# A change to a kernel

A Trainium2 kernel in Tile for eight cores. Each change is traced through the code before it is run; then its result is given, and at the end why.

## The inputs

From the reference program:

~~~python
D_MODEL = 1024
BATCH = 1
SEQ = 256
DEPTH = 2
ROPE_THETA = 10000.0
NORM_EPS = 1e-6
Q_BLOCK = 128
A_HEADS = 8
A_NOPE = 64
A_ROPE = 32
A_KV_RANK = 128
A_V_DIM = 64
A_SCALE = (A_NOPE + A_ROPE) ** -0.5
IDX_HEADS = 8
IDX_DIM = 64
TOPK_MAX = 256
B_HEADS = 4
B_QK_DIM = 64
B_V_DIM = 2 * B_QK_DIM
C_HEADS = 16
C_GROUPS = 4
C_HPG = C_HEADS // C_GROUPS
C_DIM = 64
CMP_LEN = 32
CMP_STRIDE = 16
CMP_HIDDEN = 128
SEL_BLOCK = 64
SEL_TOPN = 16
WINDOW = 512
C_Q_BLOCK = 16
D_FF = -(-8 * D_MODEL // (3 * 256)) * 256
EVEN_SPLITS = [A_HEADS * A_NOPE, A_HEADS * A_ROPE, A_KV_RANK, A_ROPE, IDX_HEADS * IDX_DIM, IDX_DIM, IDX_HEADS,
               B_HEADS * 2 * B_QK_DIM, B_HEADS * 2 * B_QK_DIM, B_HEADS * B_V_DIM]
EVEN_IN = sum(EVEN_SPLITS)
ODD_SPLITS = [C_HEADS * C_DIM] + [C_GROUPS * C_DIM] * 6 + [C_HEADS * 3]
ODD_IN = sum(ODD_SPLITS)
kernel_name = 'hybrid_dsa_diff_nsa_trunk'
_drawn_inputs = setup_float32
def setup_float32(seed: int = 0) -> dict:
    key = jax.random.key(0)
    k = jax.random.split(key, 19)
    n_even = (DEPTH + 1) // 2
    n_odd = DEPTH // 2
    out_gain = (2 * DEPTH) ** -0.5
    return {
        'x': jax.random.normal(k[0], (BATCH, SEQ, D_MODEL), jnp.float32),
        'norm_mix': _gain(k[1], (DEPTH, D_MODEL)),
        'norm_ffn': _gain(k[2], (DEPTH, D_MODEL)),
        'norm_final': _gain(k[3], (D_MODEL,)),
        'ev_w_in': _w(k[4], (n_even, D_MODEL, EVEN_IN), D_MODEL),
        'ev_kv_gain': _gain(k[5], (n_even, A_KV_RANK)),
        'ev_w_uk': _w(k[6], (n_even, A_HEADS, A_NOPE, A_KV_RANK), A_KV_RANK),
        'ev_w_uv': _w(k[7], (n_even, A_HEADS, A_KV_RANK, A_V_DIM), A_KV_RANK),
        'ev_lambda': 0.1 * jax.random.normal(k[8], (n_even, 4, B_QK_DIM), jnp.float32),
        'ev_subln': _gain(k[9], (n_even, B_V_DIM)),
        'ev_w_out': _w(k[10], (n_even, D_MODEL, D_MODEL), D_MODEL, out_gain),
        'od_w_in': _w(k[11], (n_odd, D_MODEL, ODD_IN), D_MODEL),
        'od_cmp_pe': 0.1 * jax.random.normal(k[12], (n_odd, 2, CMP_LEN, C_DIM), jnp.float32),
        'od_cmp_w1': _w(k[13], (n_odd, 2, CMP_LEN * C_DIM, CMP_HIDDEN), CMP_LEN * C_DIM),
        'od_cmp_w2': _w(k[14], (n_odd, 2, CMP_HIDDEN, C_DIM), CMP_HIDDEN),
        'od_w_out': _w(k[15], (n_odd, D_MODEL, D_MODEL), D_MODEL, out_gain),
        'ffn_w_gate': _w(k[16], (DEPTH, D_MODEL, D_FF), D_MODEL),
        'ffn_w_up': _w(k[17], (DEPTH, D_MODEL, D_FF), D_MODEL),
        'ffn_w_down': _w(k[18], (DEPTH, D_FF, D_MODEL), D_FF, out_gain),
    }
def setup_float32(seed=0):
    import zlib
    import numpy as np
    out = dict(_drawn_inputs(seed))
    spreads = {}
    factors = {'norm_mix': 3.728,
     'norm_ffn': 4.942,
     'norm_final': 9.046,
     'ev_kv_gain': 8.0,
     'ev_subln': 8.0,
     'od_cmp_pe': 14.114}
    for name, (base, spread) in spreads.items():
        noise = np.random.default_rng([zlib.crc32(name.encode()), seed]).standard_normal(out[name].shape)
        drawn = base * np.exp(spread * noise) if base else spread * noise
        out[name] = __import__('jax').numpy.asarray(drawn.astype(out[name].dtype))
    for name, factor in factors.items():
        out[name] = (out[name] * factor).astype(out[name].dtype)
    return out
def setup_inputs():
    return {k: jnp.asarray(v).astype(jnp.bfloat16) for k, v in setup_float32(0).items()}
~~~

## The kernel

This version passes the check below. Parts that the changes do not touch are left out, as marked.

~~~python
import math
import ml_dtypes
import numpy as np
from concourse import bass, mybir
from concourse.masks import make_identity
F32 = mybir.dt.float32
BF = mybir.dt.bfloat16
ALU = mybir.AluOpType
ACTF = mybir.ActivationFunctionType
AX = mybir.AxisListType
G8 = [list(range(8))]
HALF = (0, 1)
NEG = -1.0e30
# ... lines 14 to 24 left out
def _rope_tab(d):
    inv = (10000.0 ** (-np.arange(0, d, 2, dtype=np.float32) / np.float32(d))).astype(np.float32)
    ang = (np.arange(256, dtype=np.float32)[:, None] * inv[None, :]).astype(np.float32)
    c, s = np.cos(ang), np.sin(ang)
    return np.concatenate([c, c, -s, s], axis=1).astype(np.float32)
def _tables():
    bf = ml_dtypes.bfloat16
    p = np.arange(128)
    r64, r32 = _rope_tab(64), _rope_tab(32)
    rt = np.concatenate([r64, r32], 1).reshape(2, 128, 192).transpose(1, 0, 2).reshape(128, 384)
    esel = (p[:, None] % 32 == np.arange(32)[None, :]).astype(np.float32)
    esel4 = (p[:, None] % 32 == p[None, :] % 32).astype(np.float32)
    iwm = np.zeros((128, 2, 8), np.float32)
    for r in range(2):
        iwm[p, r, 2 * (p // 32) + r] = 1.0
    valid = ((np.arange(2)[None, :] * 128 + p[:, None]) >= 31).astype(np.float32)
    g64 = (p[:, None] // 64 == np.arange(2)[None, :]).astype(np.float32)
    eselg = (g64[:, :, None] * esel[:, None, :]).reshape(128, 64)
    esel4 = esel4 * g64[:, 1:2]
# ... lines 44 to 51 stand in the diff
    cmt[:15] = np.where(ok, 0.0, NEG)
    cmq = np.zeros((128, 2, 16), np.float32)
    cmq[:, :, :15] = cmt[:15].reshape(15, 2, 128).transpose(2, 1, 0)
# ... lines 55 to 66 stand in the diff
        _body(tc, ins, outs)
def _body(tc, ins, outs):
    nc = tc.nc
    out = outs[0]
    V, S, G, PE, SY = nc.vector, nc.scalar, nc.gpsimd, nc.tensor, nc.sync
    static, sbf, percore, percorebf = _tables()
    d_static = nc.inline_tensor(static, name="t_static")
    d_sbf = nc.inline_tensor(sbf, name="t_sbf")
    d_pc = nc.inline_tensor(percore, name="t_percore")
    d_pcb = nc.inline_tensor(percorebf, name="t_percorebf")
    with tc.sbuf_pool(name="sb", bufs=1) as pool, \
            tc.psum_pool(name="pmm", bufs=4) as pmm, \
            tc.psum_pool(name="ptr", bufs=2) as ptr, \
            tc.psum_pool(name="pacc", bufs=2) as pacc:
        cnt = [0]
        def sb(shape, dt, name, tag=None, bufs=1):
            if tag is None:
                return pool.tile(shape, dt, name=name)
            return pool.tile(shape, dt, name=name, tag=tag, bufs=bufs)
        def ps_of(p, tag):
            def f(shape, name, dt=F32):
                cnt[0] += 1
                return p.tile(shape, dt, name=f"{name}{cnt[0]}", tag=tag)
            return f
        pm, pt, pa = ps_of(pmm, "mm"), ps_of(ptr, "tr"), ps_of(pacc, "acc")
        def mm(o, l, r, start=True, stop=True):
            PE.matmul(o, l, r, start=start, stop=stop, skip_group_check=True)
        def exchange(dsts, srcs, **how):
            with tc.collective(replica_groups=G8, shared_outs=[d for d in dsts], sems=len(dsts)) as cc:
                incs = []
                for d, f, sem in zip(dsts, srcs, cc.sems):
                    incs.append(cc.remote_dma_broadcast_einops(d, f(), remote_sem=sem, **how))
# ... lines 99 to 102 left out
        ppid = PE.partition_id()
        hoff = (ppid % 2) * 128
        spid = S.partition_id()
        S.preload_act_table(ACTF.Exp)
        x_own = sb([64, 1024], BF, "x_own")
        x_tok = sb([128, 2, 1024], BF, "x_tok")
        xr = ins["x"][0].rearrange("(t p) f -> p t f", p=128)
        gl = sb([40, 128], BF, "gl")
        wev = ins["ev_w_in"][0].rearrange("(k p) n -> p k n", p=128)
        wX = sb([128, 8, 584], BF, "wX")
        SY.dma_start(out=x_tok[:, 0, :], in_=xr[:, 0, :])
        S.dma_start(out=x_own[0:32, :], in_=ins["x"][0, bass.ds(spid * 32, 32), :])
        SY.dma_start(out=gl[0:16, :], in_=ins["norm_mix"].rearrange("l (k p) -> (l k) p", p=128))
        SY.dma_start(out=x_tok[:, 1, :], in_=xr[:, 1, :])
        for i in range(2):
            SY.dma_start(out=wX[:, 4 * i:4 * i + 4, :], in_=wev[:, 4 * i:4 * i + 4, 928:1512])
        S.dma_start(out=x_own[32:64, :], in_=ins["x"][0, bass.ds(spid * 32, 32), :])
        SY.dma_start(out=gl[16:32, :], in_=ins["norm_ffn"].rearrange("l (k p) -> (l k) p", p=128))
        SY.dma_start(out=gl[32:40, :], in_=ins["norm_final"].rearrange("(k p) -> k p", p=128))
        tab = sb([128, 626], F32, "tab")
        SY.dma_start(out=tab[:], in_=d_static[:, :])
        pid = SY.partition_id()
# ... lines 125 to 131 stand in the diff
        SY.dma_start(out=wq[:, :, 64:96], in_=wev[:, :, bass.ds(pid * 32 + 512, 32)])
        wK = sb([128, 8, 160], BF, "wK")
        SY.dma_start(out=wK[:], in_=wev[:, :, 768:928])
        wukb = sb([64, 128], BF, "wukb")
        SY.dma_start(out=wukb[:], in_=ins["ev_w_uk"][0, bass.ds(pid, 1)].rearrange("h d c -> (h d) c"))
        kvg = sb([32, 128], BF, "kvg")
        SY.dma_start(out=kvg[:], in_=ins["ev_kv_gain"][0:1, :].to_broadcast([32, 128]))
        wB = sb([128, 8, 384], BF, "wB")
        for i, o in enumerate((1512, 2024, 2536)):
            SY.dma_start(out=wB[:, :, i * 128:(i + 1) * 128], in_=wev[:, :, bass.ds(hb * 128 + o, 128)])
        sbt = sb([128, 672], BF, "sbt")
        SY.dma_start(out=sbt[:], in_=d_sbf[:, :])
        slg = sb([128, 128], BF, "slg")
# ... lines 145 to 150 stand in the diff
            SY.dma_start(out=wg, in_=ins["ffn_w_gate"][l].rearrange("(k p) n -> p k n", p=128))
            SY.dma_start(out=wu, in_=ins["ffn_w_up"][l].rearrange("(k p) n -> p k n", p=128))
            wd = sb([128, 3, 1024], BF, f"wd{l}")
            def load_down():
                SY.dma_start(out=wd[:, 0:2, :], in_=ins["ffn_w_down"][l, 0:256, :].rearrange("(k p) n -> p k n", p=128))
                SY.dma_start(out=wd[0:96, 2, :], in_=ins["ffn_w_down"][l, 256:352, :])
            return wg, wu, wd, load_down
        idb = sb([128, 128], BF, "idb")
        make_identity(nc, idb[:])
        idf = sb([128, 128], F32, "idf")
        make_identity(nc, idf[:])
        mhalf = sb([128, 4], F32, "mhalf")
        G.memset(mhalf[:], -0.5)
        onesb = sb([128, 1], BF, "onesb")
        G.memset(onesb[:], 1.0)
# ... lines 166 to 168 left out
        sendR = sb([32, 8, 32], F32, "sendR")
# ... lines 170 to 173 left out
        for u in range(4):
            G.tensor_copy(ka[64:128, u, :], idb[64:128, 64 + u:65 + u].to_broadcast([64, 256]))
        for h in range(2):
            G.tensor_copy(kca[64:128, h, :], idb[64:128, 96 + h:97 + h].to_broadcast([64, 15]))
        sendK = sb([128, 64], F32, "sendK")
        V.memset(sendK[:], 0.0)
        va = sb([128, 2, 2, 65], BF, "va")
        V.memset(va[:, :, :, 64:65], 1.0)
        vcg = sb([15, 65], BF, "vcg")
        V.memset(vcg[:, 64:65], 1.0)
        ropet = tab[:, 0:384].rearrange("p (t c) -> p t c", t=2)
        cos64, sin64 = ropet[:, :, 0:64], ropet[:, :, 64:128]
        cos32, sin32 = ropet[:, :, 128:160], ropet[:, :, 160:192]
        esel = tab[:, 384:416]
        iwm = tab[:, 416:432].rearrange("p (r h) -> p r h", r=2)
# ... lines 189 to 200 stand in the diff
                mm(pw[:], zw[:, 0:128], zw[:])
        def rsqrt_col(dst, ss, n, eng=V):
            shp = list(dst.shape)
            tmp = pool.tile([128, shp[1]], F32, name=f"rs{cnt[0]}")
            cnt[0] += 1
            eng.tensor_scalar(tmp[0:shp[0]], ss, 1.0 / n, EPS, ALU.mult, ALU.add)
            G.tensor_tensor(dst, tmp[0:shp[0]], mhalf[0:shp[0], 0:shp[1]], ALU.pow)
        def rope_parts(u, v, src, c, s, h, eng):
            eng.tensor_tensor(u, src, c, ALU.mult)
            eng.tensor_tensor(v[:, :, 0:h], src[:, :, h:2 * h], s[:, :, 0:h], ALU.mult)
            eng.tensor_tensor(v[:, :, h:2 * h], src[:, :, 0:h], s[:, :, h:2 * h], ALU.mult)
        v4 = lambda a, n=4: a.rearrange("p (w d) -> p w d", w=n)
        warm(6)
        pgT = pa([128, 40], "pgT", BF)
        PE.transpose(pgT[:, 0:16], gl[0:16, :], idb[0:16, 0:16])
        gT = sb([128, 40], F32, "gT")
        V.tensor_copy(gT[:, 0:16], pgT[:, 0:16])
        junk = sb([128, 1024], BF, "junk")
        ssx = sb([128, 3], F32, "ssx")
        rx = sb([128, 3], F32, "rx")
        pxo = pa([128, 8, 32], "pxo", BF)
        for k in range(8):
            PE.transpose(pxo[:, k, :], x_own[0:32, k * 128:(k + 1) * 128], idb[0:32, 0:32])
        xof = sb([128, 8, 32], F32, "xof")
        xoh = sb([128, 8, 2, 32], BF, "xoh")
        for t in range(2):
            S.activation(junk[:], x_tok[:, t, :], ACTF.Square, accum_out=ssx[:, t:t + 1])
        V.tensor_tensor(xof[:], pxo[:], gT[:, 0:8].unsqueeze(2).to_broadcast([128, 8, 32]), ALU.mult)
        V.tensor_copy(xoh[:, :, 0, :], xof[:])
        V.tensor_tensor(xoh[:, :, 1, :], xof[:], xoh[:, :, 0, :], ALU.subtract)
        xohf = xoh[:].rearrange("p k a q -> p k (a q)")
        xhi = sb([128, 8, 256], BF, "xhi")
        xlo = sb([128, 8, 256], BF, "xlo")
        pxs = [pm([128, 2, 256], "px", BF) for _ in range(4)]
        for t in range(2):
            for k in range(8):
                PE.transpose(pxs[k % 4][:, k // 4, t * 128:(t + 1) * 128], x_tok[:, t, k * 128:(k + 1) * 128], idb[:])
        for k in range(8):
            px = pxs[k % 4][:, k // 4, :]
            S.activation(xhi[:, k, :], px, ACTF.Copy, scale=gT[:, k:k + 1])
            V.scalar_tensor_tensor(xlo[:, k, :], px, gT[:, k:k + 1], xhi[:, k, :], ALU.mult, ALU.subtract)
        S.activation(junk[0:64], x_own[:], ACTF.Square, accum_out=ssx[0:64, 2:3])
        rsqrt_col(rx[:, 0:2], ssx[:, 0:2], 1024.0, G)
        rsqrt_col(rx[0:64, 2:3], ssx[0:64, 2:3], 1024.0, G)
        warm(5)
        pIQ = pa([128, 336], "pIQ")
        pIK = [pa([128, 64], "pIK"), pt([128, 64], "pIK")]
        pw = pt([128, 512], "pw")
        def iq_part(ks):
            for k in ks:
                for g in range(2):
                    n = 328 if g else 256
                    mm(pIQ[g * 64:g * 64 + 64, 0:n], xohf[:, k, :], wX[:, k, g * 256:g * 256 + n], start=(k == 0), stop=(k == 7))
        def ik_part(ks):
            for k in ks:
                for t in range(2):
                    mm(pIK[t][:], xhi[:, k, t * 128:(t + 1) * 128], wX[:, k, 512:576], start=(k == 0), stop=False)
                    mm(pIK[t][:], xlo[:, k, t * 128:(t + 1) * 128], wX[:, k, 512:576], start=False, stop=(k == 7))
                mm(pw[:, 0:256], zw[:, 0:128], zw[:, 0:256])
        iq_part(range(0, 4))
        ik_part(range(0, 4))
        iq_part(range(4, 8))
        ik_part(range(4, 8))
        uq = sb([128, 256], F32, "uq")
        vq = sb([128, 256], F32, "vq")
        rope_parts(v4(uq[:]), v4(vq[:]), v4(pIQ[:, 0:256]), co64.unsqueeze(1).to_broadcast([128, 4, 64]),
                   so64.unsqueeze(1).to_broadcast([128, 4, 64]), 32, V)
        yiw = sb([128, 8], F32, "yiw")
        G.memset(yiw[0:64], 0.0)
        yk = sb([128, 2, 64], F32, "yk")
        uk = sb([128, 2, 64], F32, "uk")
        vk = sb([128, 2, 64], F32, "vk")
        vk2 = sb([128, 2, 2, 64], F32, "vk2")
# ... lines 274 to 284 stand in the diff
        V.tensor_tensor(vk2[:], vk[:].unsqueeze(2).to_broadcast([128, 2, 2, 64]), uk[:].unsqueeze(2).to_broadcast([128, 2, 2, 64]),
                        ALU.add)
# ... lines 287 to 308 stand in the diff
        rel = sb([128, 2, 256], F32, "rel")
# ... lines 310 to 401 stand in the diff
            n1 = cc.remote_dma_broadcast_einops(recvK[:], sendK[:], remote_sem=cc.sems[1], **AG)
# ... lines 403 to 453 stand in the diff
            mm(ps[:], qbT[m * 64:(m + 1) * 64, :], kbT[m * 64:(m + 1) * 64, :], start=True, stop=False)
            mm(ps[:], idb[:], cbh, start=False, stop=True)
            sB.append(ps)
        denB, mxB, nmB, rB = (sb([128, 2], F32, n) for n in ("denB", "mxB", "nmB", "rB"))
        pB = [sb([128, 256], F32, f"pB{m}") for m in range(2)]
# ... lines 459 to 536 stand in the diff
            for k in ks:
                if eng is V:
                    V.tensor_scalar(w[:, k, :], w[:, k, :], gT[:, gcol + k:gcol + k + 1], None, ALU.mult)
                else:
                    G.tensor_scalar(w[:, k, :], w[:, k, :], gT[:, gcol + k:gcol + k + 1], 1.0, ALU.mult, ALU.mult)
        oaAll = sb([128, 8, 128], BF, "oaAll")
        obAll = sb([128, 8, 128], BF, "obAll")
        exchange([oaAll[:], obAll[:]], [lambda: oaT[:].rearrange("p a f -> p (a f)"), lambda: obT[:]], **AG)
        pg2 = pt([128, 40], "pg2", BF)
        PE.transpose(pg2[:], gl[:], idb[0:40, 0:40])
        S.copy(gT[:, 16:40], pg2[:, 16:40])
        pxr = pt([128, 256], "pxr", BF)
        for t in range(2):
            PE.transpose(pxr[:, t * 128:(t + 1) * 128], xoc[:, t, :], idb[:])
        xo = sb([128, 256], F32, "xo")
        S.copy(xo[:], pxr[:])
# ... lines 553 to 555 left out
        fold(ffw0[1], 16, G, range(4, 8))
        def share(name, part):
            xa = [sb([128, 8, 128], BF, f"{name}a{t}", f"xa{t}", 2) for t in HALF]
            xf = [sb([128, 128], F32, f"{name}{t}") for t in HALF]
            def src(t):
                def f():
                    ps, res = part(t)
                    xb = sb([128, 128], BF, f"{name}b{t}")
                    V.tensor_tensor(xb[:], ps, res, ALU.add)
                    V.tensor_tensor(xf[t][:], ps, res, ALU.add)
                    return xb[:]
                return f
            exchange([a[:] for a in xa], [src(t) for t in HALF], **AG)
            return xf, xa
        def squares(name, xa, t):
            sq = sb([128, 8, 128], BF, f"{name}sq{t}", "sq", 2)
            V.tensor_tensor(sq[:, 0:5], xa[t][:, 0:5], xa[t][:, 0:5], ALU.mult)
            S.activation(sq[:, 5:8], xa[t][:, 5:8], ACTF.Square)
            return sq
        def row_rstd(name, sq, t):
            ps = pt([128, 1], f"{name}ss")
            for k in range(8):
                mm(ps[:], sq[:, k, :], onesb[:], start=(k == 0), stop=(k == 7))
            r = sb([128, 1], F32, f"{name}r{t}")
            rsqrt_col(r[:], ps[:], 1024.0)
            return r
        def ffn(l, xa, w, xres, fill, loads):
            wg, wu, wd = w[0:3]
            loads()
            sq = [squares(f"f{l}", xa, t) for t in HALF]
            pg, pu, r = [], [], []
            def up(t, ww, name):
                ps = pm([128, 352], name)
                for k in range(8):
                    mm(ps[:], xa[t][:, k, :], ww[:, k, :], start=(k == 0), stop=(k == 7))
                return ps
            acts = [sb([128, 352], BF, f"a{l}{t}", "aa", 2) for t in HALF]
            actT = [sb([128, 3, 128], BF, f"actT{l}{t}", f"actT{t}") for t in HALF]
            def act(t):
                sg = sb([128, 352], F32, f"sg{l}{t}", "sg", 2)
                S.activation(sg[:], pg[t][:], ACTF.Silu, scale=r[t][:])
                V.scalar_tensor_tensor(acts[t][:], pu[t][:], r[t][:], sg[:], ALU.mult, ALU.mult)
            def tr(t):
                pT = pt([128, 3, 128], "pactT", BF)
                for i, (o, n) in enumerate(FCH):
                    PE.transpose(pT[0:n, i, :], acts[t][:, o:o + n], idb[:])
                V.tensor_copy(actT[t][:, 0:2, :], pT[:, 0:2, :])
                S.copy(actT[t][0:96, 2, :], pT[0:96, 2, :])
            pd = [sb([128, 8, 128], BF, f"pd{l}{t}", f"pd{t}") for t in HALF]
            def down(t):
                for n4 in range(2):
                    ps = pm([128, 4, 128], "pdn")
                    for n in range(4):
                        for i, (o, sz) in enumerate(FCH):
                            mm(ps[:, n, :], wd[0:sz, i, (n4 * 4 + n) * 128:(n4 * 4 + n + 1) * 128], actT[t][0:sz, i, :],
                               start=(i == 0), stop=(i == 2))
                    (S.copy if n4 else V.tensor_copy)(pd[t][:, n4 * 4:n4 * 4 + 4, :], ps[:])
                return pd[t][:]
            pg.append(up(0, wg, "pg"))
            r.append(row_rstd(f"f{l}", sq[0], 0))
            pu.append(up(0, wu, "pu"))
            act(0)
            pg.append(up(1, wg, "pg"))
            r.append(row_rstd(f"f{l}", sq[1], 1))
            tr(0)
            pu.append(up(1, wu, "pu"))
            act(1)
            rd = [sb([128, 8, 128], BF, f"rd{l}{t}", f"rd{t}") for t in HALF]
            def second():
                tr(1)
                o = down(1)
                fill()
                return o
            exchange([a[:] for a in rd], [lambda: down(0), second], **A2A)
            def part(t):
                ps = pm([128, 128], "prd")
                for c in range(8):
                    mm(ps[:], idb[:], rd[t][:, c, :], start=(c == 0), stop=(c == 7))
                if t == 0:
                    warm(3)
                return ps[:], xres(t)
            return part
        def part1(t):
            ps = pm([128, 128], "pmix")
            for k in range(4):
                mm(ps[:], wo0[:, k, :], oav[:, 4 * t:4 * t + 4, k, :], start=(k == 0), stop=False)
            for j in range(4):
                mm(ps[:], wo0[:, 4 + j, :], obAll[:, 2 * j + t, :], start=False, stop=(j == 3))
            return ps[:], xo[:, t * 128:(t + 1) * 128]
        warm(5)
        S.preload_act_table(ACTF.Silu)
        x1, x1a = share("x1", part1)
        warm(4)
        wod = ins["od_w_in"][0].rearrange("(k p) n -> p k n", p=128)
# ... lines 650 to 654 left out
        def load1():
            G.memset(w1[0:1, 0, 0:1], 0.0)
            SY.dma_start(out=w1[:, :, 0:128], in_=wod[:, :, bass.ds(pid * 128, 128)])
            for dst, o in ((128, 1536), (192, 2048), (256, 1024), (320, 1792), (384, 2304), (448, 1280)):
                SY.dma_start(out=w1[:, :, dst:dst + 64], in_=wod[:, :, bass.ds(hb * 64 + o, 64)])
            SY.dma_start(out=w1[:, :, 512:518], in_=wod[:, :, bass.ds(pid * 6 + 2560, 6)])
            SY.dma_start(out=cw1[:, 0], in_=ins["od_cmp_w1"][0, 0].rearrange("(l p) e -> p l e", p=128))
            SY.dma_start(out=pel[:], in_=ins["od_cmp_pe"][0].rearrange("i (l m) d -> (i l) (m d)", m=2))
            SY.dma_start(out=cw2[:], in_=ins["od_cmp_w2"][0].rearrange("i e d -> e i d"))
        peT = sb([128, 32], BF, "peT")
        hbias = sb([128, 2], F32, "hbias")
        def fill0():
            ppe = pt([128, 32], "ppe", BF)
            PE.transpose(ppe[:], pel[:], idb[0:32, 0:32])
            S.copy(peT[:], ppe[:])
            pbi = pt([128, 2], "pbi")
# ... lines 671 to 673 left out
            S.copy(hbias[:], pbi[:])
# ... lines 675 to 679 left out
        G.memset(cw1[0:1, 1, 0, 0:1], 0.0)
        SY.dma_start(out=cw1[:, 1], in_=ins["od_cmp_w1"][0, 1].rearrange("(l p) e -> p l e", p=128))
        SY.dma_start(out=wo1[:], in_=ins["od_w_out"][0].rearrange("(k p) n -> p k n", p=128))
        ffw1 = load_ffn(1)
        ffw1[3]()
        S.preload_act_table(ACTF.Exp)
        fold(w1, 8, V, range(4, 6))
        fold(w1, 8, G, range(6, 8))
# ... lines 688 to 693 left out
        G.tensor_copy(rtb[:], ropet[:, :, 0:128])
# ... lines 695 to 697 left out
        sqm = [squares("m1", x2a, t) for t in HALF]
        p1 = [pm([128, 512], "p1") for _ in HALF]
        pgt, r1 = [], []
        def in_proj(t, ks):
            for k in ks:
                mm(p1[t][:], x2a[t][:, k, :], w1[:, k, 0:512], start=(k == 0), stop=(k == 7))
        def gates(t):
            pg = pt([128, 6], "pgate")
            for k in range(8):
                mm(pg[:], x2a[t][:, k, :], w1[:, k, 512:518], start=(k == 0), stop=(k == 7))
            pgt.append(pg)
        def rotate(t):
            S.activation(y1[:, t, :], p1[t][:, 0:320], ACTF.Copy, scale=r1[t][:])
# ... lines 711 to 795 left out
        def scores(u):
            h = u // 2
            ps = pm([128, 384], "sT")
# ... lines 799 to 879 left out
        def part3(t):
            ps = pm([128, 128], "pm1")
# ... lines 882 to 902 left out
~~~

## The check

Each version is built for the chip and then run in the instruction-level simulator with its race detector on. The run must end, and the outputs must be finite and agree with the reference within bounds. A version can fail by a data race, a semaphore race, a deadlock, NaN or inf, wrong values, a read of memory that it has not written, or a refusal by the build. The simulator fills memory that was never written with NaN and refuses most reads of bytes that still belong to an earlier tile. Tile gives a tile its slot at its first write; tiles of one tag take their slots in the order in which the code first writes them, while other ready work may be reordered; a deadlock over slots is found when the kernel is built. The race detector takes semaphore waits and drains, with what follows from them, as order. Queue order serves between TensorE's matmuls and transposes, except in the row-tile case below; on another engine it does not order a compute instruction's write after an earlier compute instruction's read, whatever the distance. It also counts as data races, when nothing orders them, two engines on one PSUM bank and 32-partition quadrant, reads included; two matmuls from different row tiles of one tiling mode into one bank and quadrant; and two Pool instructions in which different Q7 cores both read or both write the same 16 partitions, the cores being counted from each operand's start partition. A wait on an engine's compute instruction covers its earlier compute instructions. Most reads of SBUF or PSUM bytes last written under another tensor's name are refused, padding included.

## Change 1, to the kernel above

~~~diff
--- before.py
+++ after.py
@@ -44,8 +44,8 @@
     static = np.concatenate([rt, esel, iwm.reshape(128, 16), valid, esel4, eselg], 1).astype(np.float32)
     tri = np.where(p[None, :] <= p[:, None], 0.0, NEG)
     r4 = np.zeros((128, 128), np.float32)
-    r4[np.arange(128) % 32, np.arange(128)] = 1.0
-    r4[32:] = 0
+    for h in range(2):
+        r4[h * 32 + np.arange(128) % 32, np.arange(128)] = 1.0
     cend = np.arange(15) * 16 + 31
     ok = cend[:, None] <= np.arange(256)[None, :]
     cmt = np.zeros((128, 256), np.float32)
@@ -55,12 +55,13 @@
     sbf = np.concatenate([tri, tri.T, r4, cmt, cmq.reshape(128, 32)], 1).astype(bf)
     full = np.where(np.arange(256)[None, :] <= np.arange(256)[:, None], 0.0, NEG)
     percore = np.zeros((8, 128, 320), np.float32)
-    percorebf = np.zeros((8, 128, 512), bf)
+    percorebf = np.zeros((8, 128, 384), bf)
     for c in range(8):
         half = slice((c % 2) * 128, (c % 2) * 128 + 128)
         percore[c] = np.concatenate([r64[c * 32 + p % 32], r32[c * 32 + p % 32], r64[half]], 1)
         percorebf[c, :, :256] = full[half].astype(bf)
-        percorebf[c, :32, 256:] = full[c * 32:(c + 1) * 32].astype(bf)
+        own = full[c * 32:(c + 1) * 32] - np.arange(256)[None, :] * 2.0 ** -100
+        percorebf[c, :64, 256:384] = own.reshape(32, 2, 128).transpose(1, 0, 2).reshape(64, 128).astype(bf)
     return static, sbf, percore, percorebf
 def kernel(tc, ins, outs):
     with tc.manual_schedule():
@@ -125,7 +126,7 @@
         hb = pid // 2
         pcf = sb([128, 320], F32, "pcf")
         SY.dma_start(out=pcf[:], in_=d_pc[bass.ds(pid, 1), :, :].rearrange("a p f -> p (a f)"))
-        pcb = sb([128, 512], BF, "pcb")
+        pcb = sb([128, 384], BF, "pcb")
         SY.dma_start(out=pcb[:], in_=d_pcb[bass.ds(pid, 1), :, :].rearrange("a p f -> p (a f)"))
         wq = sb([128, 8, 96], BF, "wq")
         SY.dma_start(out=wq[:, :, 0:64], in_=wev[:, :, bass.ds(pid * 64, 64)])
@@ -145,6 +146,10 @@
         SY.dma_start(out=slg[:], in_=ins["ev_subln"][0:1, :].to_broadcast([128, 128]))
         lamb = sb([128, 256], BF, "lamb")
         SY.dma_start(out=lamb[:], in_=ins["ev_lambda"].rearrange("a i d -> a (i d)").to_broadcast([128, 256]))
+        wuv = sb([128, 8, 64], BF, "wuv")
+        SY.dma_start(out=wuv[:], in_=ins["ev_w_uv"][0].rearrange("h c d -> c h d"))
+        xoc = sb([128, 2, 128], BF, "xoc")
+        SY.dma_start(out=xoc[:], in_=xr[:, :, bass.ds(pid * 128, 128)])
         def load_ffn(l):
             wgu = sb([128, 8, 704], BF, f"wgu{l}", None)
             wg, wu = wgu[:, :, 0:352], wgu[:, :, 352:704]
@@ -189,12 +194,12 @@
         valid = tab[:, 432:434]
         esel4 = tab[:, 434:562]
         eselg = tab[:, 562:626].rearrange("p (g q) -> p g q", g=2)
-        trib, triT, r4b, cmt = sbt[:, 0:128], sbt[:, 128:256], sbt[0:32, 256:384], sbt[:, 384:640]
+        trib, triT, r4b, cmt = sbt[:, 0:128], sbt[:, 128:256], sbt[0:64, 256:384], sbt[:, 384:640]
         cmq = sbt[:, 640:672].rearrange("p (t n) -> p t n", t=2)
         co64, so64, co32, so32 = pcf[:, 0:64], pcf[:, 64:128], pcf[:, 128:160], pcf[:, 160:192]
         ch64, sh64 = pcf[:, 192:256], pcf[:, 256:320]
         cbh = pcb[:, 0:256]
-        cownb = pcb[0:32, 256:512]
+        cown2 = pcb[0:64, 256:384]
         def warm(n):
             pw = pt([128, 512], "pw")
             for _ in range(n):
@@ -274,11 +279,13 @@
         for t in range(2):
             S.activation(yk[:, t, :], pIK[t][:], ACTF.Copy, scale=rx[:, t:t + 1])
         S.copy(yiw[64:128, :], pIQ[64:128, 320:328])
-        pq = pm([128, 2, 96], "pq")
-        def pq_part(t, ks):
-            for k in ks:
-                mm(pq[:, t], xhi[:, k, t * 128:(t + 1) * 128], wq[:, k, :], start=(k == 0), stop=False)
-                mm(pq[:, t], xlo[:, k, t * 128:(t + 1) * 128], wq[:, k, :], start=False, stop=(k == 7))
+        rxh = sb([128, 1], F32, "rxh")
+        pq = [pm([128, 96], "pq") for _ in HALF]
+        yq = sb([128, 2, 96], F32, "yq")
+        def pq_part(t):
+            for k in range(8):
+                mm(pq[t][:], xhi[:, k, t * 128:(t + 1) * 128], wq[:, k, :], start=(k == 0), stop=False)
+                mm(pq[t][:], xlo[:, k, t * 128:(t + 1) * 128], wq[:, k, :], start=False, stop=(k == 7))
         iqT = sb([128, 4, 32], F32, "iqT")
         V.tensor_tensor(uq[:], uq[:], vq[:], ALU.add)
         rope_parts(uk[:], vk[:], yk[:], cos64, sin64, 32, V)
@@ -287,22 +294,29 @@
         piq = pm([128, 2, 2, 2, 32], "piq")
         for c in range(2):
             PE.transpose(piq[:, c].rearrange("p g l q -> p (g l q)"), uq[:, c * 128:(c + 1) * 128], idf[:])
-        pKo = pm([64, 160], "pKo")
-        for k in range(8):
-            mm(pKo[:], xohf[:, k, :], wK[:, k, :], start=(k == 0), stop=(k == 7))
         piw = pt([128, 8], "piw")
         mm(piw[:], esel4, yiw[:])
+        pq_part(0)
         iqh = sb([128, 2, 2, 32], F32, "iqh")
         S.copy(iqh[:], piq[:, :, :, 1, :])
+        S.copy(rxh[:], rx[:, bass.ds(spid % 2, 1)])
         pik = pa([128, 256], "pik")
         for t in range(2):
             PE.transpose(pik[:, t * 128:(t + 1) * 128], vk2[:, t].rearrange("p r d -> p (r d)"), idf[:])
+        S.activation(yq[:, 0, :], pq[0][:], ACTF.Copy, scale=rx[:, 0:1])
+        pq_part(1)
         V.tensor_tensor(iqT[:].rearrange("p (g c) q -> p c g q", g=2), piq[:, :, :, 0, :], iqh[:], ALU.add)
+        iwt = sb([128, 2, 8], F32, "iwt")
+        V.tensor_tensor(iwt[:], piw[:].unsqueeze(1).to_broadcast([128, 2, 8]), iwm, ALU.mult)
         ikT = sb([128, 256], F32, "ikT")
         V.tensor_copy(ikT[:], pik[:])
-        pq_part(0, range(0, 8))
-        iwt = sb([128, 2, 8], F32, "iwt")
-        V.tensor_tensor(iwt[:], piw[:].unsqueeze(1).to_broadcast([128, 2, 8]), iwm, ALU.mult)
+        S.activation(yq[:, 1, :], pq[1][:], ACTF.Copy, scale=rx[:, 1:2])
+        wuk = sb([64, 128], F32, "wuk")
+        G.tensor_copy(wuk[:], wukb[:])
+        uQ = sb([128, 2, 32], F32, "uQ")
+        vQ = sb([128, 2, 32], F32, "vQ")
+        rope_parts(uQ[:], vQ[:], yq[:, :, 64:96], cos32, sin32, 16, G)
+        G.tensor_tensor(vQ[:], vQ[:], uQ[:], ALU.add)
         iwc = sb([128, 2], F32, "iwc")
         V.reduce_sum(iwc[:], iwt[:], axis=AX.X)
         ew = sb([128, 2, 32], F32, "ew")
@@ -310,92 +324,92 @@
         prs = [pm([128, 256], "prel") for _ in range(2)]
         for r in (1, 0):
             mm(prs[r][:], iqT[r * 64:r * 64 + 64].rearrange("p j q -> p (j q)"), ikT[r * 64:r * 64 + 64, :])
-        pq_part(1, range(0, 4))
         for r in range(2):
             V.tensor_scalar(ew[:, r, :], esel, iwc[:, r:r + 1], None, ALU.mult)
         S.activation(rel[:, 1, :], prs[1][:], ACTF.Relu)
         V.tensor_scalar(rel[:, 0, :], prs[0][:], 0.0, None, ALU.max)
-        psc = pa([32, 256], "psc")
+        pKo = pm([64, 160], "pKo")
+        for k in range(8):
+            mm(pKo[:], xohf[:, k, :], wK[:, k, :], start=(k == 0), stop=(k == 7))
+        psc = pa([64, 128], "psc")
         for r in (1, 0):
-            mm(psc[:], ew[:, r, :], rel[:, r, :], start=(r == 1), stop=(r == 0))
-        wk = [sb([32, 256], F32, f"wk{i}") for i in range(2)]
-        V.tensor_tensor(wk[0][:], psc[:], cownb, ALU.add)
-        m8 = sb([32, 8, 8], F32, "m8")
-        def topk(rounds):
+            for h in HALF:
+                mm(psc[h * 32:h * 32 + 32, :], ew[:, r, :], rel[:, r, h * 128:(h + 1) * 128], start=(r == 1), stop=(r == 0))
+        yK = sb([64, 160], F32, "yK")
+        S.activation(yK[:], pKo[:], ACTF.Copy, scale=rx[0:64, 2:3])
+        sc = sb([64, 128], F32, "sc")
+        wk = sb([64, 128], F32, "wk")
+        m8 = sb([64, 8, 8], F32, "m8")
+        V.tensor_tensor(sc[:], psc[:], cown2, ALU.add)
+        def topk(rounds, fill=()):
+            fill = list(fill)
             for i in rounds:
-                V.max(m8[:, i, :], wk[i % 2][:])
-                V.match_replace(wk[(i + 1) % 2][:], m8[:, i, :], wk[i % 2][:], -3.0e38)
-        topk(range(5))
+                src = sc if i == 0 else wk
+                V.max(m8[:, i, :], src[:])
+                if fill:
+                    fill.pop(0)()
+                if i < 7:
+                    V.match_replace(wk[:], m8[:, i, :], src[:], -3.0e38)
+                if fill:
+                    fill.pop(0)()
         yB = sb([128, 3, 128], F32, "yB")
         vB = sb([128, 2, 128], BF, "vB")
         uB = sb([128, 3, 128], F32, "uB")
         vBr = sb([128, 3, 128], F32, "vBr")
-        rxh = sb([128, 1], F32, "rxh")
-        pq_part(1, range(4, 8))
-        yK = sb([64, 160], F32, "yK")
-        S.activation(yK[:], pKo[:], ACTF.Copy, scale=rx[0:64, 2:3])
-        yq = sb([128, 2, 96], F32, "yq")
-        for t in range(2):
-            S.activation(yq[:, t, :], pq[:, t], ACTF.Copy, scale=rx[:, t:t + 1])
-        wuk = sb([64, 128], F32, "wuk")
-        G.tensor_copy(wuk[:], wukb[:])
-        uQ = sb([128, 2, 32], F32, "uQ")
-        vQ = sb([128, 2, 32], F32, "vQ")
-        rope_parts(uQ[:], vQ[:], yq[:, :, 64:96], cos32, sin32, 16, G)
-        G.tensor_tensor(vQ[:], vQ[:], uQ[:], ALU.add)
+        def brope(i, c, s, eng):
+            u, v, y = (v4(a[:, i], 2) for a in (uB, vBr, yB))
+            return [lambda: eng.tensor_tensor(u, y, c, ALU.mult),
+                    lambda: eng.tensor_tensor(v[:, :, 0:32], y[:, :, 32:64], s[:, :, 0:32], ALU.mult),
+                    lambda: eng.tensor_tensor(v[:, :, 32:64], y[:, :, 0:32], s[:, :, 32:64], ALU.mult),
+                    lambda: eng.tensor_tensor(vBr[:, i], vBr[:, i], uB[:, i], ALU.add)]
         pBq = pm([128, 128], "pBq")
-        for k in range(8):
-            mm(pBq[:], xhi[:, k, bass.ds(hoff, 128)], wB[:, k, 0:128], start=(k == 0), stop=False)
-            mm(pBq[:], xlo[:, k, bass.ds(hoff, 128)], wB[:, k, 0:128], start=False, stop=(k == 7))
+        def bq(ks):
+            for k in ks:
+                mm(pBq[:], xhi[:, k, bass.ds(hoff, 128)], wB[:, k, 0:128], start=(k == 0), stop=False)
+                mm(pBq[:], xlo[:, k, bass.ds(hoff, 128)], wB[:, k, 0:128], start=False, stop=(k == 7))
         pk32 = pa([32, 160], "pk32")
         mm(pk32[:], esel[0:64, :], yK[:])
-        pBk = [pm([128, 128], "pBk") for _ in range(2)]
-        def bk(t):
-            for k in range(8):
-                mm(pBk[t][:], xhi[:, k, t * 128:(t + 1) * 128], wB[:, k, 128:256], start=(k == 0), stop=False)
-                mm(pBk[t][:], xlo[:, k, t * 128:(t + 1) * 128], wB[:, k, 128:256], start=False, stop=(k == 7))
-        bk(0)
+        pqn = pt([64, 256], "pqn")
+        for t in range(2):
+            PE.transpose(pqn[:, t * 128:(t + 1) * 128], yq[:, t, 0:64], idf[:])
+        pqr = pt([32, 256], "pqr")
+        for t in range(2):
+            PE.transpose(pqr[:, t * 128:(t + 1) * 128], vQ[:, t, :], idf[:])
+        bq(range(0, 4))
         yk32 = sb([32, 160], F32, "yk32")
         S.copy(yk32[:], pk32[:])
         ssc = sb([32, 1], F32, "ssc")
         S.activation(junk[0:32, 0:128], yk32[:, 0:128], ACTF.Square, accum_out=ssc[:])
-        rc = sb([32, 1], F32, "rc")
-        rsqrt_col(rc[:], ssc[:], 128.0, G)
-        ckv = sb([32, 128], F32, "ckv")
-        S.activation(ckv[:], yk32[:, 0:128], ACTF.Copy, scale=rc[:])
+        qTn = sb([64, 256], F32, "qTn")
+        S.copy(qTn[:], pqn[:])
+        S.copy(sendR[:], pqr[:].rearrange("p (s f) -> p s f", s=8))
         kro = sb([32, 32], F32, "kro")
         krt = sb([32, 32], F32, "krt")
+        rc = sb([32, 1], F32, "rc")
         rope_parts(v4(kro[:], 1), v4(krt[:], 1), v4(yk32[:, 128:160], 1), co32[0:32].unsqueeze(1), so32[0:32].unsqueeze(1), 16, G)
-        G.tensor_tensor(ckv[:], ckv[:], kvg[:], ALU.mult)
+        rsqrt_col(rc[:], ssc[:], 128.0, G)
         G.tensor_tensor(kro[:], kro[:], krt[:], ALU.add)
-        pqn = pt([64, 256], "pqn")
-        for t in range(2):
-            PE.transpose(pqn[:, t * 128:(t + 1) * 128], yq[:, t, 0:64], idf[:])
-        qTn = sb([64, 256], F32, "qTn")
-        S.copy(qTn[:], pqn[:])
-        S.copy(rxh[:], rx[:, bass.ds(spid % 2, 1)])
-        S.activation(yB[:, 2, :], pBq[:], ACTF.Copy, scale=rxh[:])
-        S.activation(yB[:, 0, :], pBk[0][:], ACTF.Copy, scale=rx[:, 0:1])
-        pqr = pt([32, 256], "pqr")
-        for t in range(2):
-            PE.transpose(pqr[:, t * 128:(t + 1) * 128], vQ[:, t, :], idf[:])
-        S.copy(sendR[:], pqr[:].rearrange("p (s f) -> p s f", s=8))
+        ckg = sb([32, 128], F32, "ckg")
+        topk(range(0, 2), [lambda: None, lambda: None, lambda: V.tensor_tensor(ckg[:], yk32[:, 0:128], kvg[:], ALU.mult)])
         pql = pm([128, 256], "pql")
         mm(pql[:], wuk[:], qTn[:])
+        bq(range(4, 8))
+        ckv = sb([32, 128], F32, "ckv")
+        S.activation(ckv[:], ckg[:], ACTF.Copy, scale=rc[:])
         S.copy(sendQ[:], pql[:].rearrange("p (s f) -> p s f", s=8))
         pkT = pt([128, 64], "pkT")
         PE.transpose(pkT[:, 0:32], ckv[:], idf[0:32, 0:32])
         PE.transpose(pkT[0:32, 32:64], kro[:], idf[0:32, 0:32])
+        S.activation(yB[:, 2, :], pBq[:], ACTF.Copy, scale=rxh[:])
         S.copy(sendK[:, 0:32], pkT[:, 0:32])
         S.copy(sendK[0:32, 32:64], pkT[0:32, 32:64])
-        bk(1)
-        S.activation(yB[:, 1, :], pBk[1][:], ACTF.Copy, scale=rx[:, 1:2])
+        lam_init = 0.8 - 0.6 * math.exp(0.0)
+        lp = sb([128, 2, 64], F32, "lp")
+        lv = lamb[:].rearrange("p (a b d) -> p a b d", a=2, b=2)
+        G.tensor_tensor(lp[:], lv[:, :, 0, :], lv[:, :, 1, :], ALU.mult)
         recvK = sb([128, 8, 64], F32, "recvK")
         recvQ = sb([128, 8, 32], F32, "recvQ")
         recvR = sb([32, 8, 32], F32, "recvR")
-        def brope(i, c, sn, eng):
-            rope_parts(v4(uB[:, i], 2), v4(vBr[:, i], 2), v4(yB[:, i], 2), c, sn, 32, eng)
-            eng.tensor_tensor(vBr[:, i], vBr[:, i], uB[:, i], ALU.add)
         with tc.collective(replica_groups=G8, shared_outs=[recvK[:], recvQ[:], recvR[:]], sems=3) as cc:
             n2 = cc.remote_dma_broadcast_einops(recvR[:], sendR[:], remote_sem=cc.sems[2], **A2A)
             n0 = cc.remote_dma_broadcast_einops(recvQ[:], sendQ[:], remote_sem=cc.sems[0], **A2A)
@@ -403,51 +417,85 @@
             cc.wait_inc(cc.sems[2], n2, acquire=[recvR[:]])
             cc.wait_inc(cc.sems[0], n0, acquire=[recvQ[:]])
             cc.wait_inc(cc.sems[1], n1, acquire=[recvK[:]])
-        wuv = sb([128, 8, 64], BF, "wuv")
-        G.memset(wuv[0:1, 0, 0:1], 0.0)
-        SY.dma_start(out=wuv[:], in_=ins["ev_w_uv"][0].rearrange("h c d -> c h d"))
-        xoc = sb([128, 2, 128], BF, "xoc")
-        SY.dma_start(out=xoc[:], in_=xr[:, :, bass.ds(pid * 128, 128)])
         wo0 = sb([128, 8, 128], BF, "wo0")
+        G.memset(wo0[0:1, 0, 0:1], 0.0)
         SY.dma_start(out=wo0[:], in_=ins["ev_w_out"][0].rearrange("(k p) n -> p k n", p=128))
         ffw0 = load_ffn(0)
         ffw0[3]()
-        brope(2, ch64.unsqueeze(1).to_broadcast([128, 2, 64]), sh64.unsqueeze(1).to_broadcast([128, 2, 64]), G)
-        for t, eng in ((0, G), (1, V)):
-            if t:
-                topk(range(5, 7))
-            brope(t, cos64[:, t:t + 1, :].to_broadcast([128, 2, 64]), sin64[:, t:t + 1, :].to_broadcast([128, 2, 64]), eng)
-        topk(range(7, 8))
-        biasA = sb([32, 256], BF, "biasA")
-        V.tensor_scalar(biasA[:], wk[0][:], -2.0e38, NEG, ALU.is_gt, ALU.mult)
-        for t in range(2):
+        ls = sb([128, 2], F32, "ls")
+        le = sb([128, 2], F32, "le")
+        for i in range(2):
+            S.activation(junk[:, 0:64], lp[:, i, :], ACTF.Copy, accum_out=ls[:, i:i + 1])
+        S.activation(le[:], ls[:], ACTF.Exp)
+        pBk = [pm([128, 128], "pBk") for _ in range(2)]
+        for t in HALF:
+            for k in range(8):
+                mm(pBk[t][:], xhi[:, k, t * 128:(t + 1) * 128], wB[:, k, 128:256], start=(k == 0), stop=False)
+                mm(pBk[t][:], xlo[:, k, t * 128:(t + 1) * 128], wB[:, k, 128:256], start=False, stop=(k == 7))
+            S.activation(yB[:, t, :], pBk[t][:], ACTF.Copy, scale=rx[:, t:t + 1])
+        topk(range(2, 4))
+        topk(range(4, 8), brope(2, ch64.unsqueeze(1).to_broadcast([128, 2, 64]), sh64.unsqueeze(1).to_broadcast([128, 2, 64]), V))
+        for f in brope(0, cos64[:, 0:1, :].to_broadcast([128, 2, 64]), sin64[:, 0:1, :].to_broadcast([128, 2, 64]), G):
+            f()
+        nlam = sb([128, 1], F32, "nlam")
+        G.tensor_tensor(nlam[:], le[:, 1:2], le[:, 0:1], ALU.subtract)
+        G.tensor_scalar(nlam[:], nlam[:], -lam_init, 0.0, ALU.add, ALU.add)
+        slgf = sb([128, 128], F32, "slgf")
+        G.tensor_scalar(slgf[:], slg[:], 1.0 - lam_init, 0.0, ALU.mult, ALU.add)
+        kr = brope(1, cos64[:, 1:2, :].to_broadcast([128, 2, 64]), sin64[:, 1:2, :].to_broadcast([128, 2, 64]), V)
+        mhi = m8[32:64].rearrange("p a b -> p (a b)")
+        mrev = bass.AP(tensor=mhi.tensor, offset=mhi.offset + 63, ap=[list(mhi.ap[0]), [-1, 64]])
+        mb = sb([32, 64], F32, "mb")
+        thr = sb([64, 1], F32, "thr")
+        biasA = sb([64, 128], BF, "biasA")
+        V.tensor_copy(mb[:], mrev)
+        kr[0]()
+        V.tensor_tensor(mb[:], mb[:], m8[0:32].rearrange("p a b -> p (a b)"), ALU.max)
+        kr[1]()
+        V.tensor_reduce(mb[:, 0:1], mb[:], axis=AX.X, op=ALU.min)
+        kr[2]()
+        for h in HALF:
+            V.tensor_scalar(thr[h * 32:h * 32 + 32], mb[:, 0:1], -1.0e29, None, ALU.max)
+        kr[3]()
+        V.tensor_scalar(biasA[:], sc[:], thr[:], NEG, ALU.is_lt, ALU.mult)
+        SC = 96.0 ** -0.5
+        denA, mxA, nmA, rA = (sb([128, 2], F32, n) for n in ("denA", "mxA", "nmA", "rA"))
+        pA = [sb([128, 256], BF, f"pA{r}") for r in range(2)]
+        qlT = recvQ[:].rearrange("p h q -> p (h q)")
+        qrT = recvR[:].rearrange("p h q -> p (h q)")
+        def bv(t):
             ps = pm([128, 128], "pBv")
             for k in range(8):
                 mm(ps[:], xhi[:, k, t * 128:(t + 1) * 128], wB[:, k, 256:384], start=(k == 0), stop=(k == 7))
             S.activation(vB[:, t, :], ps[:], ACTF.Copy, scale=rx[:, t:t + 1])
+        bv(0)
         pqb = pt([128, 128], "pqb")
         PE.transpose(pqb[:], vBr[:, 2, :], idf[:])
         qbT = sb([128, 128], F32, "qbT")
         S.copy(qbT[:], pqb[:])
+        sA = []
+        for r in range(2):
+            ps = pa([128, 256], "sA")
+            mm(ps[:], qlT[:, r * 128:(r + 1) * 128], recvK[:, :, 0:32], start=True, stop=False)
+            mm(ps[:], qrT[:, r * 128:(r + 1) * 128], recvK[0:32, :, 32:64], start=False, stop=False)
+            sA.append(ps)
+        ckvT = sb([128, 256], F32, "ckvT")
+        S.copy(ckvT[:].rearrange("p (r q) -> p r q", r=8), recvK[:, :, 0:32])
+        bv(1)
+        for r in range(2):
+            for h in HALF:
+                mm(sA[r][:, h * 128:(h + 1) * 128], r4b[h * 32:h * 32 + 32, :], biasA[h * 32:h * 32 + 32, :], start=False, stop=(h == 1))
         pkb = pt([128, 256], "pkb")
         for t in range(2):
             PE.transpose(pkb[:, t * 128:(t + 1) * 128], vBr[:, t, :], idf[:])
         kbT = sb([128, 256], F32, "kbT")
         S.copy(kbT[:], pkb[:])
-        lam_init = 0.8 - 0.6 * math.exp(0.0)
-        lp = sb([128, 2, 64], F32, "lp")
-        lv = lamb[:].rearrange("p (a b d) -> p a b d", a=2, b=2)
-        G.tensor_tensor(lp[:], lv[:, :, 0, :], lv[:, :, 1, :], ALU.mult)
-        ls = sb([128, 2], F32, "ls")
-        le = sb([128, 2], F32, "le")
-        for i in range(2):
-            S.activation(junk[:, 0:64], lp[:, i, :], ACTF.Copy, accum_out=ls[:, i:i + 1])
-        S.activation(le[:], ls[:], ACTF.Exp)
-        nlam = sb([128, 1], F32, "nlam")
-        G.tensor_tensor(nlam[:], le[:, 1:2], le[:, 0:1], ALU.subtract)
-        G.tensor_scalar(nlam[:], nlam[:], -lam_init, 0.0, ALU.add, ALU.add)
-        slgf = sb([128, 128], F32, "slgf")
-        G.tensor_scalar(slgf[:], slg[:], 1.0 - lam_init, 0.0, ALU.mult, ALU.add)
+        for r in range(2):
+            V.reduce_max(mxA[:, r:r + 1], sA[r][:], axis=AX.X)
+            V.tensor_scalar(nmA[:, r:r + 1], mxA[:, r:r + 1], -SC, None, ALU.mult)
+        pck = pt([128, 2, 128], "pck")
+        for t in range(2):
+            PE.transpose(pck[:, t, :], ckvT[:, t * 128:(t + 1) * 128], idf[:])
         sB = []
         for m in range(2):
             ps = pm([128, 256], "sB")
@@ -459,78 +507,56 @@
         for m in range(2):
             V.reduce_max(mxB[:, m:m + 1], sB[m][:], axis=AX.X)
         V.tensor_scalar(nmB[:], mxB[:], -0.125, None, ALU.mult)
-        SC = 96.0 ** -0.5
-        denA, mxA, nmA, rA = (sb([128, 2], F32, n) for n in ("denA", "mxA", "nmA", "rA"))
-        pA = [sb([128, 256], BF, f"pA{r}") for r in range(2)]
-        qlT = recvQ[:].rearrange("p h q -> p (h q)")
-        qrT = recvR[:].rearrange("p h q -> p (h q)")
-        sA = []
         for r in range(2):
-            ps = pa([128, 256], "sA")
-            mm(ps[:], qlT[:, r * 128:(r + 1) * 128], recvK[:, :, 0:32], start=True, stop=False)
-            mm(ps[:], qrT[:, r * 128:(r + 1) * 128], recvK[0:32, :, 32:64], start=False, stop=False)
-            mm(ps[:], r4b, cownb, start=False, stop=False)
-            sA.append(ps)
+            S.activation(pA[r][:], sA[r][:], ACTF.Exp, scale=SC, bias=nmA[:, r:r + 1], accum_out=denA[:, r:r + 1])
         for m in range(2):
             S.activation(pB[m][:], sB[m][:], ACTF.Exp, scale=0.125, bias=nmB[:, m:m + 1], accum_out=denB[:, m:m + 1])
-        ckvT = sb([128, 256], F32, "ckvT")
-        S.copy(ckvT[:].rearrange("p (r q) -> p r q", r=8), recvK[:, :, 0:32])
-        for r in range(2):
-            mm(sA[r][:], r4b, biasA[:], start=False, stop=True)
-        pck = pt([128, 2, 128], "pck")
-        for t in range(2):
-            PE.transpose(pck[:, t, :], ckvT[:, t * 128:(t + 1) * 128], idf[:])
         ckvb = sb([128, 2, 128], BF, "ckvb")
         S.copy(ckvb[:], pck[:])
+        pps = [pt([128, 2, 128], "ppT", BF) for _ in range(2)]
+        pTa = sb([128, 2, 2, 128], BF, "pTa")
+        for r in range(2):
+            V.reciprocal(rA[:, r:r + 1], denA[:, r:r + 1])
+            V.tensor_scalar(pA[r][:], pA[r][:], rA[:, r:r + 1], None, ALU.mult)
+            for kt in range(2):
+                PE.transpose(pps[r][:, kt, :], pA[r][:, kt * 128:(kt + 1) * 128], idb[:])
         rB1 = sb([128, 1], F32, "rB1")
         aB = sb([128, 256], BF, "aB")
         V.reciprocal(rB[:], denB[:])
         V.tensor_tensor(rB1[:], rB[:, 1:2], nlam[:], ALU.mult)
         V.tensor_scalar(pB[1][:], pB[1][:], rB1[:], None, ALU.mult)
         V.scalar_tensor_tensor(aB[:], pB[0][:], rB[:, 0:1], pB[1][:], ALU.mult, ALU.add)
+        S.copy(pTa[:, 0], pps[0][:])
+        S.copy(pTa[:, 1], pps[1][:])
         paT = pt([128, 256], "paT", BF)
         for kt in range(2):
             PE.transpose(paT[:, kt * 128:(kt + 1) * 128], aB[:, kt * 128:(kt + 1) * 128], idb[:])
-        for r in range(2):
-            V.reduce_max(mxA[:, r:r + 1], sA[r][:], axis=AX.X)
-            V.tensor_scalar(nmA[:, r:r + 1], mxA[:, r:r + 1], -SC, None, ALU.mult)
         aT = sb([128, 256], BF, "aT")
         V.tensor_copy(aT[:], paT[:])
+        pol = pm([128, 256], "pol")
+        for r in range(2):
+            for kt in range(2):
+                mm(pol[:, r * 128:(r + 1) * 128], ckvb[:, kt, :], pTa[:, r, kt, :], start=(kt == 0), stop=(kt == 1))
         pob = pm([128, 128], "pob")
         for kt in range(2):
             mm(pob[:], aT[:, kt * 128:(kt + 1) * 128], vB[:, kt, :], start=(kt == 0), stop=(kt == 1))
-        S.activation(pA[0][:], sA[0][:], ACTF.Exp, scale=SC, bias=nmA[:, 0:1], accum_out=denA[:, 0:1])
-        S.activation(pA[1][:], sA[1][:], ACTF.Exp, scale=SC, bias=nmA[:, 1:2], accum_out=denA[:, 1:2])
+        olT = sb([128, 256], BF, "olT")
+        V.tensor_copy(olT[:], pol[:])
         ob = sb([128, 128], F32, "ob")
         S.copy(ob[:], pob[:])
         ssb = sb([128, 1], F32, "ssb")
         S.activation(junk[:, 0:128], ob[:], ACTF.Square, accum_out=ssb[:])
         rb = sb([128, 1], F32, "rb")
         rsqrt_col(rb[:], ssb[:], 128.0, G)
-        pps = [pt([128, 2, 128], "ppT", BF) for _ in range(2)]
-        pTa = sb([128, 2, 2, 128], BF, "pTa")
-        pol = pm([128, 256], "pol")
-        for r in range(2):
-            V.reciprocal(rA[:, r:r + 1], denA[:, r:r + 1])
-            V.tensor_scalar(pA[r][:], pA[r][:], rA[:, r:r + 1], None, ALU.mult)
-            for kt in range(2):
-                PE.transpose(pps[r][:, kt, :], pA[r][:, kt * 128:(kt + 1) * 128], idb[:])
-        S.copy(pTa[:, 0], pps[0][:])
-        V.tensor_copy(pTa[:, 1], pps[1][:])
-        for r in range(2):
-            for kt in range(2):
-                mm(pol[:, r * 128:(r + 1) * 128], ckvb[:, kt, :], pTa[:, r, kt, :], start=(kt == 0), stop=(kt == 1))
-        olT = sb([128, 256], BF, "olT")
-        V.tensor_copy(olT[:], pol[:])
-        obn = sb([128, 128], BF, "obn")
-        V.scalar_tensor_tensor(obn[:], ob[:], rb[:], slgf[:], ALU.mult, ALU.mult)
         poa = pm([128, 4, 32], "poa")
         for h in range(8):
             mm(poa[(h % 2) * 64:(h % 2) * 64 + 64, h // 2, :], wuv[:, h, :], olT[:, h * 32:(h + 1) * 32])
+        oaT = sb([128, 4, 32], BF, "oaT")
+        S.copy(oaT[:], poa[:])
+        obn = sb([128, 128], BF, "obn")
+        V.scalar_tensor_tensor(obn[:], ob[:], rb[:], slgf[:], ALU.mult, ALU.mult)
         pobT = pt([128, 128], "pobT", BF)
         PE.transpose(pobT[:], obn[:], idb[:])
-        oaT = sb([128, 4, 32], BF, "oaT")
-        S.copy(oaT[:], poa[:])
         obT = sb([128, 128], BF, "obT")
         V.tensor_copy(obT[:], pobT[:])
         def fold(w, gcol, eng, ks=range(8)):
~~~

### Trace

**Step 1. Hunks in order.**
- `r4` gets ones in rows 0-63, as two stacked 32-row selectors.
- `percorebf` shrinks from 512 to 384 columns. Columns 256-383 of rows 0-63 hold the core's 32 query rows as two 128-key halves, with `- j * 2.0 ** -100` added.
- `pcb` narrows to 384. The `wuv` and `xoc` loads move to the front.
- `r4b` becomes `sbt[0:64, 256:384]`, and `cown2 = pcb[0:64, 256:384]` replaces `cownb`.
- `pq` becomes two "mm" tiles; `rxh`, `yq`, `wuk`, `uQ`, `vQ` and `pKo` move.
- `psc` becomes [64,128], with the halves stacked on partitions. `sc`, one `wk` and `m8` [64,8,8] are new.
- `topk` takes fill lambdas and `brope` returns lambdas. `ckg` is new.
- The selection becomes a merge: `mrev`, `mb`, `thr`, `biasA` [64,128].
- The path A bias is added to `sA` per half, and the `cownb` matmul goes. Softmax A moves ahead of B, and the tail is reordered.

**Step 2. Tables.** `own.reshape(32, 2, 128).transpose(1, 0, 2).reshape(64, 128)` puts query q, half h at row h*32+q, columns being keys h*128 to h*128+127. Row 33 is query 1, keys 128-255. The 2^-100 multiples need j ≤ 255, which fits bf16's eight significant bits; they order exact-zero scores by index and vanish against ordinary scores. At NEG they vanish too. `r4` rows 32-63 have column p set where p % 32 equals row - 32, as intended. All sliced bytes of `pcb` and `sbt` are written by their DMAs.

**Step 3. Are the new `psc` matmuls safe within one bank?** Each is `mm(psc[h * 32:h * 32 + 32, :], ew[:, r, :], rel[...])`, with K=128 and M=32. The order is (r1,h0), (r1,h1), (r0,h0), (r0,h1). The halves are different column tiles in quadrants 0 and 1, and both use all 128 rows. The Trainium skill's PSUM page says `first_mm` clears a bank only over the quadrants written, so (r1,h1) leaves quadrant 0's bits alone. Both r=0 trips then add. This place is sound.

**Step 4. Does the merge give the right threshold?** For i=0, `src = sc`; `V.max` fills `m8[:,0,:]` and `match_replace` writes `wk`. A middle trip, i=4, works on `wk` in place. At i=7 only the max is written, so all 64 entries are filled. `topk(range(4, 8), ...)` pops four lambdas in trips 4 and 5, so none of `brope(2)` is lost.

`mrev` starts at element 63 of partitions 32-63 with step -1. Max(a_i, b_(63-i)) over two descending lists is the top 64 of the union, and its minimum is the 64th largest. `thr` is floored at -1e29, so every causal -1e30 entry is below it; with fewer than 64 valid keys all valid ones remain. `biasA` therefore carries the causal mask too, which covers the removed `cownb` matmul. Values are right, and no infinity arises.

**Step 5. Operands.** `tensor_copy(mb[:], mrev)` reads partitions 32-63 and writes 0-31, as single-input. The following max has both inputs at partition 0. `thr[32:64]` is written from `mb` at partition 0, again with one tensor input. `thr` is fully written before `biasA` reads it. No two-input VectorE instruction starts in different quadrants here.

**Step 6. Do the PSUM slots close a cycle?** Tag "mm", four slots, in first-write order: piq 0, pq0 1, pq1 2, prs[1] 3, prs[0] 0, pKo 1, pBq 2, pql 3, pBk0 0, pBk1 1, bv(0) 2, bv(1) 3, sB 0 and 1, pol 2, pob 3, poa 0. Each earlier occupant's reader is emitted without needing the later tile: `yq` frees pq, `yK` frees pKo, `yB[:, 2]` frees pBq before bv(0).

Tag "tr": pqn, pqr, pkT, pqb, pkb, pck, pps[0], pps[1], paT. paT needs pps[0]'s reader `S.copy(pTa[:, 0], ...)`, which stands before it. In the changed part, tag "acc" ends with psc, pk32, sA[0], sA[1]; psc is read into `sc` and pk32 into `yk32` beforehand. No cycle is visible.

**Step 7. Moved reads.** `rxh` is copied from `rx` after both `rsqrt_col` calls. `ckg` is written in the third fill of the first `topk`, before `ckv` reads it. `lp`, `ls`, `le` and `nlam` follow in order, as does `slgf`. `wo0` gets its memset before its DMA. `rb` and `rA` each precede their readers. Nothing is read unwritten.

**Step 8. The bias matmuls into `sA`.** The lines are:

`mm(sA[r][:, h * 128:(h + 1) * 128], r4b[h * 32:h * 32 + 32, :], biasA[h * 32:h * 32 + 32, :], start=False, stop=(h == 1))`

- r=0, h=0: operands at partitions 0-31, K=32, row tile 0; output on all 128 partitions, columns 0-127 of sA[0]'s bank.
- r=0, h=1: operands at partitions 32-63, K=32, row tile 32; output on all 128 partitions, columns 128-255 of the same bank.
- r=1 repeats this in sA[1]'s bank.

Are disjoint columns enough? sA[0] is [128,256] fp32, 1 KiB per partition, inside one 2 KiB bank. Both matmuls write all four quadrants of it. The PSUM page states that two TensorE writes from different row tiles of one tiling mode into one bank and quadrant collide, and that software must order them.

Is there an order? The two are adjacent on the TensorE queue. Both wait only on `biasA` from one VectorE instruction, so when the first may start so may the second. No other engine's result depends on the first and feeds the second. Queue order does not serve across row tiles, and Tile adds only queue order between two TensorE instructions. The semaphores on `sA`'s readers come after both. The pair is unordered on every schedule.

**Step 9. Do comparable pairs share the fault?** `prs[r]` and `sB[m]` use row tiles 0 and 64, but each has its own PSUM tile and thus its own bank. `poa` uses column tiles with K=128. The removed lines used `r4b` on rows 0-31 only. The `sA` pair is alone in mixing row tiles in one bank within one tiling mode, among the pairs named here.

**Step 10. Weighing.** The arithmetic of the split selection holds, the slots show no cycle, and no operand examined looks illegal to the builder. What remains is certain: `r4b`/`biasA` halves at partitions 0 and 32 write one bank of `sA[r]` with nothing between them. The forecast is a data race, reported at r=0, h=1 against r=0, h=0.

Verdict before the run: it fails with a data race (chance of passing: 5 in 100).

### Result

The version failed with a data race.

~~~text
concourse.bass_interp.WorkerRaceCondition: Worker process crashed during simulation: 1 (exit code 1), 2 (exit code 1), 3 (exit code 1), 4 (exit code 1), 5 (exit code 1), 6 (exit code 1), 7 (exit code 1)
Worker 1 raised bass_rust.PsumBankConflict: PSUM bank conflict (core 0): PE WRITE(sA35_630) and the earlier PE WRITE(sA35_630) both use PSUM bank 6, partitions 0-31, and nothing orders them: the earlier instruction is PE instruction #418 and engine PE is only synchronized with PE instructions through #379. PSUM collision: two Tensor Engine matmuls from different row tiles (stationary operands at SBUF partitions 0 and 32, tiling mode 32x128) write the same PSUM bank quadrant (partitions 0-127 and 0-127) without ordering. The PE array runs different row tiles of one tiling mode concurrently; on  [cut]
Prior Instruction I-648 :  PE Matmult wait:S[DVE_88]>=63 out=[dt.float32@sA35_630_set:[[256, 128], [1, 128]]] in=[dt.bfloat16@biasA_599_set:[[128, 32], [1, 128]], dt.bfloat16@sbt_147_set+256:[[672, 32], [1, 128]]] start_tensor_calc=False stop_tensor_calc=False tile_size=(32, 128) tile_position=(0, 0) ldweights=False  layer=timed_kernel
Current Instruction I-649 :  PE Matmult out=[dt.float32@sA35_630_set+128:[[256, 128], [1, 128]]] in=[dt.bfloat16@biasA_599_set+4096:[[128, 32], [1, 128]], dt.bfloat16@sbt_147_set+21760:[[672, 32], [1, 128]]] start_tensor_calc=False stop_tensor_calc=True tile_size=(32, 128) tile_position=(32, 0) ldweights=False  update:S[PE_88]+=2 layer=timed_kernel
Prior Instruction Traceback:
File "kernel.py", line 68, in kernel
_body(tc, ins, outs)
File "kernel.py", line 487, in _body
mm(sA[r][:, h * 128:(h + 1) * 128], r4b[h * 32:h * 32 + 32, :], biasA[h * 32:h * 32 + 32, :], start=False, stop=(h == 1))
File "kernel.py", line 94, in mm
PE.matmul(o,
~~~

## Trying a fix

Step 8 found this: the message's I-648 and I-649 are its h=0 and h=1 matmuls into `sA[0]`, row tiles 0 and 32, bank 6. A repair must put both halves in one row tile; a zero-padded `biasA` lets one matmul do it.

~~~diff
--- before.py
+++ after.py
@@ -448,5 +448,6 @@
         mb = sb([32, 64], F32, "mb")
         thr = sb([64, 1], F32, "thr")
-        biasA = sb([64, 128], BF, "biasA")
+        biasA = sb([64, 256], BF, "biasA")
+        V.memset(biasA[:], 0.0)
         V.tensor_copy(mb[:], mrev)
         kr[0]()
@@ -458,5 +459,7 @@
             V.tensor_scalar(thr[h * 32:h * 32 + 32], mb[:, 0:1], -1.0e29, None, ALU.max)
         kr[3]()
-        V.tensor_scalar(biasA[:], sc[:], thr[:], NEG, ALU.is_lt, ALU.mult)
+        for h in HALF:
+            hs = slice(h * 32, h * 32 + 32)
+            V.tensor_scalar(biasA[hs, h * 128:(h + 1) * 128], sc[hs], thr[hs], NEG, ALU.is_lt, ALU.mult)
         SC = 96.0 ** -0.5
         denA, mxA, nmA, rA = (sb([128, 2], F32, n) for n in ("denA", "mxA", "nmA", "rA"))
@@ -484,6 +487,5 @@
         bv(1)
         for r in range(2):
-            for h in HALF:
-                mm(sA[r][:, h * 128:(h + 1) * 128], r4b[h * 32:h * 32 + 32, :], biasA[h * 32:h * 32 + 32, :], start=False, stop=(h == 1))
+            mm(sA[r][:], r4b, biasA[:], start=False, stop=True)
         pkb = pt([128, 256], "pkb")
         for t in range(2):
~~~

One K=64 matmul from partition 0 now adds both halves, so no second row tile meets it in the bank of `sA[r]`. The memset zeros the off-diagonal blocks, and both stacked selectors then give each column half its own rows only. `biasA` grows from 256 to 512 bytes per partition, its size before the change. The likelier remaining risk is a fault in the reordered tail, or wrong values from the merged selection, neither of which the stopped run has tested. Chance of passing: 84 in 100.

The patched version passed the check.

The run confirms that the patched version ends, agrees with the reference and has no race; it was not run on a chip. The patch cures the fault and keeps the split selection, giving up only the compact `biasA`, its single write and the separate bias matmul for each half. "A repair must put both halves in one row tile" is too strong: a semaphore wait between the two matmuls would also remove the collision.

## Why change 1 failed

The rule that decides the case, given by the check and the Trainium skill's PSUM page, is that different row tiles of one tiling mode may not write one bank and quadrant unordered, and TensorE queue order does not serve there. Before the change, `r4b` and `biasA` both lay on rows 0-31, so these matmuls shared one row tile. A chip is exposed too: the page measured this kind of pair as error 1004 at four or more fp32 columns.

The trace in hindsight. The forecast was right, and step 8 decided it. Step 6 is incomplete: its "tr" list begins at `pqn`, leaving out the earlier `piw`, whose reader `iwt` stands before `pqn`, and it ends at `paT`, leaving out `pobT`, which follows `S.copy(pTa[:, 1], pps[1][:])`, the reader of the slot's earlier tile `pps[1]`. Step 9's "The `sA` pair is alone in mixing row tiles in one bank" holds for the pairs it names within one tiling mode (`sB[1]` mixes row tiles 64 and 0 in different modes), but left-out lines could not be checked. The patched version, which keeps the merge and the reordered tags, settles for the simulator the doubts about slots and selection values.

To carry over. When matmuls of one tiling mode have operands in different row tiles, as here at partitions 0 and 32, check whether they write one PSUM bank and quadrant with neither a semaphore wait that covers the earlier matmul nor an explicit drain between them: disjoint columns and TensorE queue order do not separate different row tiles.
